# A change to a kernel

A Trainium2 kernel in raw Bass. Each change is traced through the code before it is run; then its result is given, and at the end why.

## The inputs

From the reference program:

~~~python
D_MODEL = 1024
BATCH = 1
SEQ = 1024
DEPTH = 1
EPS = 1e-6
D_CONV = D_MODEL // 2
CONV_K = 3
HEAD_DIM = 64
N_HEADS = (D_MODEL // 2) // HEAD_DIM
N_KV_HEADS = 2
GQA_GROUP = N_HEADS // N_KV_HEADS
D_ATTN = N_HEADS * HEAD_DIM
D_KV = N_KV_HEADS * HEAD_DIM
WINDOW = 128
BLK = 128
D_MIX = D_CONV + D_ATTN
D_IN_PROJ = 3 * D_CONV + D_ATTN + 2 * D_KV
N_EXPERTS = 64
TOP_K = 8
N_GROUPS = 8
TOPK_GROUPS = 4
D_EXPERT = D_MODEL // 4
ROUTED_SCALE = 2.5
MOE_BLK = 128
kernel_name = "hymba_conv_swa_sink_alibi_moe_block"
_drawn_inputs = setup_inputs
def setup_inputs(seed: int = 0) -> dict:
    key = jax.random.key(seed)
    ks = jax.random.split(key, 20)
    f32 = jnp.float32
    nrm = lambda k, shape, scale: jax.random.normal(k, shape, f32) * scale
    gain = lambda k, shape: 1.0 + 0.02 * jax.random.normal(k, shape, f32)
    L = DEPTH
    return {
        "x": jax.random.normal(ks[0], (BATCH, SEQ, D_MODEL), f32),
        "mix_norm_w": gain(ks[1], (L, D_MODEL)),
        "w_in": nrm(ks[2], (L, D_MODEL, D_IN_PROJ), D_MODEL ** -0.5),
        "conv_w": nrm(ks[3], (L, CONV_K, D_CONV), CONV_K ** -0.5),
        "q_norm_w": gain(ks[4], (L, HEAD_DIM)),
        "k_norm_w": gain(ks[5], (L, HEAD_DIM)),
        "sinks": nrm(ks[6], (L, N_HEADS), 0.5),
        "conv_out_norm_w": gain(ks[7], (L, D_CONV)),
        "attn_out_norm_w": gain(ks[8], (L, D_ATTN)),
        "w_out": nrm(ks[9], (L, D_MIX, D_MODEL), D_MIX ** -0.5),
        "ffn_norm_w": gain(ks[10], (L, D_MODEL)),
        "w_router": nrm(ks[11], (L, D_MODEL, N_EXPERTS), D_MODEL ** -0.5),
        "router_bias": nrm(ks[12], (L, N_EXPERTS), 0.01),
        "w_exp_gate": nrm(ks[13], (L, N_EXPERTS, D_MODEL, D_EXPERT), D_MODEL ** -0.5),
        "w_exp_up": nrm(ks[14], (L, N_EXPERTS, D_MODEL, D_EXPERT), D_MODEL ** -0.5),
        "w_exp_down": nrm(ks[15], (L, N_EXPERTS, D_EXPERT, D_MODEL), D_EXPERT ** -0.5),
        "w_sh_gate": nrm(ks[16], (L, D_MODEL, D_EXPERT), D_MODEL ** -0.5),
        "w_sh_up": nrm(ks[17], (L, D_MODEL, D_EXPERT), D_MODEL ** -0.5),
        "w_sh_down": nrm(ks[18], (L, D_EXPERT, D_MODEL), D_EXPERT ** -0.5),
    }
def setup_inputs(seed=0):
    import zlib
    import numpy as np
    out = dict(_drawn_inputs(seed))
    spreads = {}
    factors = {}
    for name, (base, spread) in spreads.items():
        noise = np.random.default_rng([zlib.crc32(name.encode()), seed]).standard_normal(out[name].shape)
        drawn = base * np.exp(spread * noise) if base else spread * noise
        out[name] = __import__('jax').numpy.asarray(drawn.astype(out[name].dtype))
    for name, factor in factors.items():
        out[name] = (out[name] * factor).astype(out[name].dtype)
    return out
~~~

## The kernel

This version passes the check below. Parts that the changes do not touch are left out, as marked.

~~~python
from contextlib import ExitStack
import concourse.bass as bass
from concourse import mybir
F32 = mybir.dt.float32
BF16 = mybir.dt.bfloat16
I32 = mybir.dt.int32
ALU = mybir.AluOpType
ACT = mybir.ActivationFunctionType
AX = mybir.AxisListType
P = 128
EPS = 1e-6
BIG = 1e30
# ... lines 13 to 15 left out
        self.t, self.par, self.buf, self.use = t, t % 2, (t + 1) % 3, t // 3 + 1
        self.rows = slice(t * P, (t + 1) * P)
def hymba_moe(nc, x, mix_norm_w, w_in, conv_w, q_norm_w, k_norm_w, sinks, conv_out_norm_w, attn_out_norm_w,
              w_out, ffn_norm_w, w_router, router_bias, w_exp_gate, w_exp_up, w_exp_down, w_sh_gate, w_sh_up,
              w_sh_down, out):
    S, D = x.shape[1], x.shape[2]
    DC = conv_w.shape[2]
    HD = q_norm_w.shape[1]
    NH = sinks.shape[1]
# ... lines 25 to 27 left out
    NKV = DKV // HD
    HP = NH // NKV
# ... lines 30 to 33 left out
    NT = S // P
    KT = D // P
    FT = FE // P
    assert NT == 8 and KT == 8 and NKV == 2 and DC == DA == 512 and FT == 2
    HB = P // 2
    JMAX = S * TOPK // P + NE // 2
    JT = JMAX + 6
# ... lines 41 to 43 left out
    NSH = NT - 2
# ... lines 45 to 50 left out
    with ExitStack() as ctx:
        def sb(name, shape, dt=F32):
            return ctx.enter_context(nc.sbuf_tensor(name, shape, dt))
        def sem(name):
            return ctx.enter_context(nc.semaphore(name))
        u_dram = nc.dram_tensor("u_dram", [S + 2, DC], F32).ap()
        xn_dram = nc.dram_tensor("xn_dram", [S, D], F32).ap()
        xnT_dram = nc.dram_tensor("xnT_dram", [S, D], F32).ap()
        x1_dram = nc.dram_tensor("x1_dram", [S, D], F32).ap()
        table = nc.dram_tensor("slot_table", [NE * ROW, 2], F32).ap()
        psP = ctx.enter_context(nc.psum_tensor("psP", [P, 2, 512], F32))
        psT = ctx.enter_context(nc.psum_tensor("psT", [P, 8, 128], F32))
        psW = ctx.enter_context(nc.psum_tensor("psW", [P, 4, 512], F32))
# ... lines 64 to 81 left out
        convw = sb("convw", [P, 3, DC])
        ffnw = sb("ffnw", [P, D])
# ... lines 84 to 86 left out
        one_col = sb("one_col", [P, 1])
        AREA = 14 * 1024
        area = sb("area", [P, AREA])
# ... lines 90 to 96 left out
        pT = cut(NH * 2 * P).rearrange("p (h k) -> p h k", k=P)
        xn = cut(D)
        uT = cut(D).rearrange("p (k n) -> p k n", k=KT)
        yT = xnT = cut(D).rearrange("p (k n) -> p k n", k=KT)
# ... lines 101 to 105 left out
        setup = pT.rearrange("p h k -> p (h k)")
# ... lines 107 to 115 left out
        qT = sb("qT", [P, HP, P])
        kT = sb("kT", [P, 2, P])
        junk = sb("junk", [P, D], BF16)
        dsq = qn = sb("dsq", [P, DA])
        st_x = sb("st_x", [P, 3])
        st_q = sb("st_q", [P, 3, NH + NKV])
        st_s = sb("st_s", [P, 8, NH])
# ... lines 123 to 149 left out
        xg = cut(2 * D).rearrange("p (b n) -> p b n", b=2)
        cut(D)
        ysb = cut(2 * D).rearrange("p (b n) -> p b n", b=2)
# ... lines 153 to 155 left out
        tab_i = cut(JT).bitcast(I32)
        tab_w = cut(JT)
        tabB_i = cut(JT)[0:HB, :].bitcast(I32)
        gu_b = [gu0.rearrange("p m (k f) -> p m k f", k=KT), gu1.rearrange("p m (k f) -> p m k f", k=KT)]
        dn_b = wts[:, NSLOT * SLOTW:NSLOT * SLOTW + FT * D]
        sg, hh = dsq[:, 0:FE], dsq[:, FE:2 * FE]
# ... lines 162 to 168 stand in the diff
        jend_col = sb("jend_col", [NE, 1])
        ended = sb("ended", [NE, 2 * JT], BF16)
        ring_i = sb("ring_i", [P, JT + 1], I32)
# ... lines 172 to 190 left out
        x1_st = [sem(f"x1_st{b}") for b in range(2)]
# ... lines 192 to 194 left out
        s_txn = sem("txn")
        s_tqk = sem("tqk")
# ... lines 197 to 202 stand in the diff
        s_logits = sem("logits")
        s_position = sem("position")
# ... lines 205 to 208 left out
        s_exps = sem("exps")
        s_pT_ready = sem("pT_ready")
        s_o_norm = sem("o_norm")
# ... lines 212 to 222 left out
        s_xn_ready = sem("xn_ready")
# ... lines 224 to 230 left out
        s_n_jobs = sem("n_jobs_ready")
# ... lines 232 to 235 left out
        s_tab = sem("tab")
        s_sc_tab = sem("sc_tab")
        s_xg_t = sem("xg_t")
        s_gu = sem("gu")
        s_silu = sem("silu")
# ... lines 241 to 243 left out
        s_down = sem("down")
# ... lines 245 to 259 left out
        g_ld = [sem(f"g_ld{b}") for b in range(2)]
# ... lines 261 to 279 left out
        TB, TL = tiles[-2:]
        def shared_place(j):
            return xT_shared[j], r_ld[j]
        def pair_counts(eng, c):
            return (eng.value_load(n_jobs[0:1, 2 + c:3 + c], min_val=MIN_JOBS // 2 - c, max_val=JMAX // 2),
                    eng.value_load(n_jobs[0:1, 4 + c:5 + c], min_val=MIN_JOBS // 4 - c, max_val=JMAX // 4))
        def routed_jobs(eng, c, jobs, counts=None):
# ... lines 287 to 305 left out
        def _(sp):
# ... lines 307 to 332 left out
            def store_xnT(T):
                sp.wait_ge(s_xnT_ready, T.t + 1)
                sp.dma_start(xnT_dram[T.rows, :], xnT.rearrange("p k n -> p (k n)")).then_inc(s_xnT_st, 16)
            shift_u(tiles[0])
            def step(T, N, NN, B):
# ... lines 338 to 341 left out
                if B and NN:
                    sp.wait_ge(x1_st[B.par], (B.t // 2 + 1) * 16)
                    sp.wait_ge(s_xn_ready, T.t * 3)
# ... lines 345 to 347 left out
                if B:
                    store_xnT(B)
# ... lines 350 to 354 left out
            def load_dn(slot, down):
                w = wts[:, slot * SLOTW + 2 * GUW:(slot + 1) * SLOTW]
                sp.dma_start(w, down.rearrange("(p k) f -> p (k f)", k=FT)).then_inc(dn_ld[slot], 16)
            def load_w(slot, gate, up, down):
                load_gu(slot, gate, up)
                load_dn(slot, down)
            def shared_xT(j):
                buf, ld = shared_place(j)
                sp.dma_start(buf.rearrange("p k n -> p (k n)"), xnT_dram[j * P:(j + 1) * P, :]).then_inc(ld, 16)
# ... lines 364 to 368 left out
            shared_xT(0)
            load_w(0, w_sh_gate[0], w_sh_up[0], w_sh_down[0])
            sp.wait_ge(s_conv, 6 * NT)
# ... lines 372 to 380 stand in the diff
            shared_xT(3)
            shared_xT(4)
            store_xnT(TB)
            sp.wait_ge(s_xnT_st, 16 * (NT - 1))
# ... lines 385 to 392 stand in the diff
            sp.wait_ge(s_xnT_st, 16 * NT)
            sp.wait_ge(s_xn_ready, 3 * NT)
            shared_xT(7)
            for j in range(3, NSH - 1):
                shared_out(j)
            def expert(w, e):
                return w[0, bass.ds(e, 1)].rearrange("a k f -> (a k) f")
# ... lines 400 to 402 left out
            sp.wait_ge(s_n_jobs, 4)
            with sp.Fori(0, (NE - NSLOT) // NSLOT) as i:
                for k in range(NSLOT):
                    e = i * NSLOT + NSLOT + k
                    slot = (k + 1) % NSLOT
                    ended_at = sp.value_load(jend_i[0:1, bass.ds(e - NSLOT, 1)], min_val=0, max_val=JMAX)
                    sp.wait_ge(s_gu, ended_at + NSH)
# ... lines 410 to 413 left out
            sp.wait_ge(s_gu, ended_at + NSH)
# ... lines 415 to 433 left out
        def _(pool):
# ... lines 435 to 476 left out
            nc.gpsimd.iota(eo_i, pattern=[[S, NE]], base=0, channel_multiplier=0).then_inc(s_const_pool, 1)
            nc.gpsimd.iota(tok_i[:, :, :], pattern=[[P, NT], [0, 8]], base=0, channel_multiplier=1) \
                .then_inc(s_const_pool, 1)
            def store(T):
                pool.wait_ge(s_xn_ready, (T.t + 1) * 3)
                pool.dma_start(xn_dram[T.rows, :], xn).then_inc(s_xn_st, 16)
                pool.dma_start(x1_dram[T.rows, :], x_sb[:, T.buf]).then_inc(x1_st[T.par], 16)
            def rsqrt_qk(T):
                rsqrt(st_q[:, 2, :], st_q[:, 1, :], NH + NKV, s_qk_norm, T.t * 8 + 5)
            def rsqrt_yc(T):
                rsqrt(st_y[:, 2, 0:1], st_y[:, 1, 0:1], 1, s_yc_rms, T.t * 2 + 1)
            def rsqrt_ya(T):
                rsqrt(st_y[:, 2, 1:2], st_y[:, 1, 1:2], 1, s_ya_rms, T.t * 2 + 1)
            def rsqrt_xn(T):
                rsqrt(st_n[:, 2:3], st_n[:, 1:2], 1, s_xn_ready, T.t * 3 + 1)
            def scatter_slots(t):
# ... lines 493 to 497 left out
                for j in range(8):
                    n = t * 8 + j
                    pool.indirect_dma_start(out=table[:, :],
                                            out_offset=bass.IndirectOffsetOnAxis(ap=slot_i[:, n:n + 1], axis=0),
                                            in_=pay[:, t, j, :], in_offset=None).then_inc(s_sc_tab, 16)
# ... lines 503 to 505 left out
            def step(T, N, NN, B):
                if B:
                    rsqrt_xn(B)
                    store(B)
                if T.t >= 2:
                    scatter_slots(T.t - 2)
                rsqrt_ya(T)
# ... lines 513 to 516 left out
                if N:
                    rsqrt_yc(N)
# ... lines 519 to 526 stand in the diff
            scatter_slots(NT - 1)
            pool.wait_ge(s_sc_tab, 16 * NT * 8)
            pool.wait_ge(s_jobrow, 4)
            for b in range(2):
                pool.indirect_dma_start(out=tabT[0:JMAX, b * HB:(b + 1) * HB, :].rearrange("p j c -> p (j c)"),
                                        out_offset=None, in_=table.rearrange("(r j) c -> r (j c)", j=HB),
# ... lines 533 to 546 stand in the diff
                pool.wait_ge(s_idx_cp, copies + 2)
                pool.wait_ge(s_y_ready, j + 1)
                for b in range(2):
                    pool.wait_ge(sh_st[b], 8 * NSH)
                for b in range(2):
                    r = slice(b * HB, (b + 1) * HB)
                    pool.wait_ge(s_added[b], (j - NSH) * 16)
                    carry(pool)
                    pool.indirect_dma_start(out=(out2, x1_dram)[b][:, :],
# ... lines 556 to 577 stand in the diff
            for b in range(2):
                pool.wait_ge(s_added[b], n * 16)
# ... lines 580 to 586 left out
        def _(pe):
# ... lines 588 to 596 left out
            def project(T, g, ks=range(KT)):
# ... lines 598 to 604 left out
                for k in ks:
                    i = mm(psP[:, bank, 0:n], uT[:, k, :], w_in_sb[:, k, c0:c0 + n], k == 0, k == KT - 1)
                if KT - 1 in ks:
                    i.then_inc(s_proj, 1)
            def t_qk(T):
                pe.wait_ge(s_qk_norm, (T.t + 1) * 8)
                for hp in range(HP):
                    nc.tensor.transpose(psW[:, 0, hp * P:(hp + 1) * P], qn[:, hp * P:(hp + 1) * P], ident[:, :])
                nc.tensor.transpose(psP[:, (NGR * T.t + 4) % 2, 2 * P:3 * P], kn[:, :], ident[:, :]).then_inc(s_tqk, 1)
            def scores(T):
# ... lines 615 to 619 left out
                for hp in range(HP):
                    for half in range(0 if T.t else 1, 2):
                        for kv in range(NKV):
                            r = slice(kv * HD, (kv + 1) * HD)
                            h = kv * HP + hp
# ... lines 625 to 647 stand in the diff
                if T.t:
                    pe.wait_ge(s_xnT_ready, T.t)
# ... lines 650 to 661 left out
            def t_xn(T):
                pe.wait_ge(s_xn_ready, (T.t + 1) * 3)
                for k in range(KT):
                    i = nc.tensor.transpose(psT[:, k, :], xn[:, k * P:(k + 1) * P], ident[:, :])
                i.then_inc(s_txn, 1)
            def router(T):
                pe.wait_ge(s_xnT_ready, T.t + 1)
                for k in range(KT):
                    i = mm(psW[:, 1, 0:NE], xnT[:, k, :], wr[:, k, :], k == 0, k == KT - 1)
                i.then_inc(s_logits, 1)
# ... lines 672 to 676 left out
            def step(T, N, NN, B):
                first = B is None
                if N:
                    project(N, 0, range(0, 6 if first else KT))
                if first:
# ... lines 682 to 686 left out
                if first:
# ... lines 688 to 691 left out
                if B:
                    t_xn(B)
                if B and N:
                    project(N, 2)
                t_p(T, first)
                if B and N:
                    project(N, 3, range(0, 3))
                if first:
                    project(N, 3, range(3, 5))
                p_v(T, first)
                if B:
                    router(B)
                if N:
                    project(N, 3, range(5 if first else 3, KT))
# ... lines 706 to 719 left out
            def t_job(j, par, nth):
                pe.wait_ge(g_ld[par], nth * 16)
                if not (isinstance(j, int) and j == NSH):
                    pe.wait_ge(s_xT_ready, j - NSH)
                for k in range(KT):
                    i = nc.tensor.transpose(psT[:, k, :], xg[:, par, k * P:(k + 1) * P], ident[:, :])
                i.then_inc(s_xg_t, 1)
            def gate_up_late(t, ks):
# ... lines 728 to 735 left out
                if KT - 1 in ks:
                    i.then_inc(s_gu, 1)
# ... lines 738 to 754 left out
            def gate_up(j, ks=range(KT)):
                buf, ld = shared_place(j)
                if 0 in ks:
                    pe.wait_ge(ld, 16)
                    if j >= 2:
                        pe.wait_ge(s_hT_ready, j - 1)
                w = wts[:, 0:2 * GUW].rearrange("p (m k f) -> p m k f", m=2, k=KT)
                for k in ks:
                    i = mm(psP[:, j % 2, :].rearrange("p (m f) -> p m f", m=2), buf[:, k, :], w[:, :, k, :], k == 0,
                           k == KT - 1)
                if KT - 1 in ks:
                    i.then_inc(s_gu, 1)
            def gate_up_halves(j, par, w0):
# ... lines 768 to 770 left out
                w = wts[:, bass.ds(w0, 2 * GUW)].rearrange("p (m k f) -> p m k f", m=2, k=KT)
                for k in range(KT):
                    mm(psP[0:HB, par, :].rearrange("p (m f) -> p m f", m=2), xT[par][:, k, 0:HB], w[:, :, k, :], k == 0,
                       k == KT - 1)
                    i = mm(psP[HB:P, par, :].rearrange("p (m f) -> p m f", m=2), xT[par][:, k, HB:P], gu_b[par][:, :, k, :],
                           k == 0, k == KT - 1)
                i.then_inc(s_gu, 1)
            def t_h(j, to):
                pe.wait_ge(s_h_ready, j + 1)
                for f in range(FT):
                    i = nc.tensor.transpose(to[:, f * P:(f + 1) * P], hh[:, f * P:(f + 1) * P], ident[:, :])
                i.then_inc(s_th, 1)
            def down(j, ns=(0, 1)):
                if 0 in ns:
                    pe.wait_ge(s_hT_ready, j + 1)
                    pe.wait_ge(dn_ld[0], 16)
                    if j >= 1:
                        pe.wait_ge(s_y_ready, j)
                for n in ns:
                    for f in range(FT):
                        o = 2 * GUW + f * D + n * 512
                        i = mm(psW[:, 2 + n, :], hT[(j + 1) % 2][:, f, :], wts[:, o:o + 512], f == 0, f == FT - 1)
                if 1 in ns:
                    i.then_inc(s_down, 1)
            def down_halves(j, w0):
# ... lines 796 to 798 left out
                for n in range(2):
                    for f in range(FT):
                        o = f * D + n * 512
                        mm(psW[0:HB, 2 + n, :], hT[0][:, f, 0:HB], wts[:, bass.ds(w0 + (2 * GUW + o), 512)], f == 0,
# ... lines 803 to 813 left out
            pe.wait_ge(s_proj_out, NT * NGR)
            pe.wait_ge(gu_ld[0], 32)
# ... lines 816 to 876 stand in the diff
                    r = i * 2 + k
                    was = pe.value_load(ring_i[0:1, bass.ds(r, 1)], min_val=0, max_val=NE)
                    now = pe.value_load(ring_i[0:1, bass.ds(r + 1, 1)], min_val=1, max_val=NE)
                    gate_up_halves(r + NSH, k, (now % NSLOT) * SLOTW)
                    down_halves(r + NSH - 1, (was % NSLOT) * SLOTW)
                    t_job(r + NSH + 2, k, i + 2)
                    t_h(r + NSH, psW[:, 0, :])
            routed_jobs(pe, 0, jobs, counts)
            n = pe.value_load(n_jobs[0:1, 0:1], min_val=MIN_JOBS, max_val=JMAX)
            last = pe.value_load(ring_i[0:1, bass.ds(n, 1)], min_val=0, max_val=NE)
# ... lines 887 to 896 left out
        def _(act):
            A = nc.scalar.activation
            def x_square(T):
                act.wait_ge(x_ld[T.buf], T.use * 16)
                A(junk[:, :], x_sb[:, T.buf], ACT.Square, accum_out=st_x[:, 0:1]).then_inc(s_x_sq, 1)
            def read_group(T, g):
# ... lines 903 to 905 left out
                if name == "kv":
                    dst = kv_sb[:, T.par, :]
                if g == 0:
                    act.wait_ge(s_x_rms, (T.t + 1) * 2)
                if T.t:
# ... lines 911 to 919 left out
                    if name == "kv":
                        act.wait_ge(s_pv, T.t)
                act.wait_ge(s_proj, T.t * NGR + g + 1)
                A(dst, psP[:, bank, 0:n], ACT.Copy, scale=st_x[:, 2:3]).then_inc(s_proj_out, 1)
            def read_qk(T):
# ... lines 925 to 927 left out
                A(qT.rearrange("p h n -> p (h n)"), psW[:, 0, :], ACT.Copy, scale=qw[:, 0:1]).then_inc(s_qkT, 1)
                A(kT[:, T.par, :], psP[:, (NGR * T.t + 4) % 2, 2 * P:3 * P], ACT.Copy, scale=kw[:, 0:1]).then_inc(s_qkT, 1)
            def exps(T, first):
                a = P if first else 0
                act.wait_ge(s_soft, (T.t + 1) * 5)
                for h in range(NH):
                    A(s_sb[:, h, a:2 * P], s_sb[:, h, a:2 * P], ACT.Exp, bias=st_s[:, 2, h:h + 1],
                      accum_out=st_s[:, 4, h:h + 1]).then_inc(s_exps, 1)
                A(st_s[:, 5, :], st_s[:, 3, :], ACT.Exp).then_inc(s_exps, 1)
            def read_p(T, first):
                act.wait_ge(s_pt, T.t + 1)
                if first:
                    act.wait_ge(s_init_st, 32)
                    act.wait_ge(s_const_dve, CD + 3 + NH)
                    A(pT[:, :, :].rearrange("p (h a) k -> p h a k", a=2)[:, :, 1, :],
                      psW[:, :, :].rearrange("p b (a c k) -> p (b a) c k", a=2, c=2)[:, :, 1, :], ACT.Copy) \
                        .then_inc(s_pT_ready, 1)
                else:
                    act.wait_ge(s_pv, T.t)
                    A(pT.rearrange("p h k -> p (h k)"), psW[:, :, :].rearrange("p b n -> p (b n)"), ACT.Copy) \
                        .then_inc(s_pT_ready, 1)
            def y_conv_square(T):
                act.wait_ge(s_conv, (T.t + 1) * 6)
                A(junk[:, 0:DC], y_conv, ACT.Square, accum_out=st_y[:, 0, 0:1]).then_inc(s_yc_sq, 1)
            def y_conv_scale(T):
                act.wait_ge(s_yc_rms, (T.t + 1) * 2)
                A(y_conv, y_conv, ACT.Copy, scale=st_y[:, 2, 0:1]).then_inc(s_yc_scaled, 1)
            def y_attn_square(T):
                act.wait_ge(s_o_norm, (T.t + 1) * 3)
                A(junk[:, DC:2 * DC], y_attn, ACT.Square, accum_out=st_y[:, 0, 1:2]).then_inc(s_ya_sq, 1)
            def y_attn_scale(T):
                act.wait_ge(s_ya_rms, (T.t + 1) * 2)
                A(y_attn, y_attn, ACT.Copy, scale=st_y[:, 2, 1:2]).then_inc(s_ya_scaled, 1)
            def x1_square(T):
                act.wait_ge(s_x1_ready, T.t + 1)
                A(junk[:, :], x_sb[:, T.buf], ACT.Square, accum_out=st_n[:, 0:1]).then_inc(s_x1_sq, 1)
            def read_xn(T):
                act.wait_ge(s_txn, T.t + 1)
                act.wait_ge(s_outproj, T.t + 1)
                A(xnT, psT[:, :, :], ACT.Copy).then_inc(s_xnT_ready, 1)
            def sigmoid(T):
                act.wait_ge(s_logits, T.t + 1)
                act.wait_ge(s_yT_ready, T.t + 1)
                A(sc[:, :], psW[:, 1, 0:NE], ACT.Sigmoid).then_inc(s_sigm, 1)
            def step(T, N, NN, B):
                first = B is None
                if B:
                    x1_square(B)
                if N:
                    read_group(N, 0)
                if first:
# ... lines 979 to 981 left out
                exps(T, first)
                if B and N:
                    read_group(N, 1)
                if B:
                    read_xn(B)
                if N:
                    read_group(N, 2)
                read_p(T, first)
                y_attn_square(T)
                if B:
                    sigmoid(B)
                y_attn_scale(T)
# ... lines 994 to 1009 left out
            def silu(j, par):
                act.wait_ge(s_gu, j + 1)
                if not (isinstance(j, int) and j == 0):
                    act.wait_ge(s_h_ready, j)
                A(sg, psP[:, par, 0:FE], ACT.Silu).then_inc(s_silu, 1)
            def read_h(j):
                act.wait_ge(s_th, j + 1)
                if isinstance(j, int) and j < NSH:
                    if j >= 2:
                        act.wait_ge(s_down, j - 1)
                    A(hT[(j + 1) % 2].rearrange("p f n -> p (f n)"), psP[:, j % 2, 0:FE], ACT.Copy).then_inc(s_hT_ready, 1)
                else:
                    act.wait_ge(s_down, j)
                    A(hT[0].rearrange("p f n -> p (f n)"), psW[:, 0, 0:FE], ACT.Copy).then_inc(s_hT_ready, 1)
            def read_y(j, par, static):
# ... lines 1025 to 1029 left out
                    act.wait_ge(s_added[0], (j - (NSH + 1)) * 16)
                    act.wait_ge(s_added[1], (j - (NSH + 1)) * 16)
                A(ysb[:, par], psW[:, 2:4, :].rearrange("p a n -> p (a n)"), ACT.Copy).then_inc(s_y_ready, 1)
# ... lines 1033 to 1051 stand in the diff
            read_h(NSH - 1)
            act.wait_ge(s_n_jobs, 4)
            n_less_2 = act.value_load(n_jobs[0:1, 1:2], min_val=MIN_JOBS - 2, max_val=JMAX - 2)
            silu(NSH, 0)
            read_h(NSH)
            silu(NSH + 1, 1)
            read_y(NSH, 0, True)
            read_h(NSH + 1)
            def jobs(i, ks):
                for k in ks:
                    j = i * 2 + (NSH + 2 + k)
                    silu(j, k)
                    read_y(j - 1, 1 - k, False)
                    read_h(j)
# ... lines 1066 to 1070 left out
            for t in range(NLATE):
                silu(n_less_2 + (NSH + 2 + t), t)
                act.wait_ge(s_th, n_less_2 + (NSH + 3 + t))
                act.wait_ge(s_down, n_less_2 + (NSH + 1 + t))
                A(hT[(t + 1) % 2].rearrange("p f n -> p (f n)"), psP[:, t, 0:FE], ACT.Copy).then_inc(s_hT_ready, 1)
        @block.vector
        def _(dve):
# ... lines 1078 to 1080 left out
            def constants():
                dve.wait_ge(s_const_pool, 15)
                V.memset(one_col[:, :], 1.0).then_inc(s_const_dve, 1)
                V.memset(zrow[:, :], 0.0).then_inc(s_const_dve, 1)
                V.memset(msum[:, 0, :], 0.0).then_inc(s_const_dve, 1)
                V.memset(tabT[:, :, 0], float(S)).then_inc(s_const_dve, 1)
# ... lines 1087 to 1091 left out
                V.tensor_scalar(eo_bf[32:33, :], eo_i[32:33, :], float(ROW - S) / S, None, ALU.mult) \
# ... lines 1093 to 1104 left out
                for h in range(NH):
                    V.scalar_tensor_tensor(out=bias[:, h, :], in0=dist, scalar=-(2.0 ** (-8.0 * (h + 1) / NH)),
                                           in1=far, op0=ALU.mult, op1=ALU.add).then_inc(s_const_dve, 1)
                dve.wait_ge(s_const_dve, CD + 3 + NH)
                dve.wait_ge(s_const_ld, 16 * N_CONST)
            def x_rms(T):
                dve.wait_ge(s_x_sq, T.t + 1)
                mean_eps(st_x[:, 1:2], st_x[:, 0:1], D, s_x_rms)
# ... lines 1113 to 1121 left out
            def conv(T):
# ... lines 1123 to 1125 left out
                V.tensor_tensor(u2, u2, convw[:, 0, :], ALU.mult).then_inc(s_conv, 1)
                V.tensor_tensor(u1, u1, convw[:, 1, :], ALU.mult).then_inc(s_conv, 1)
# ... lines 1128 to 1130 left out
                V.tensor_tensor(u1, u_sb, convw[:, 2, :], ALU.mult).then_inc(s_conv, 1)
# ... lines 1132 to 1142 left out
            def qk_norm(T):
# ... lines 1144 to 1150 left out
                V.tensor_reduce(st_q[:, 0, 0:NH], dsq[:, :].rearrange("p (h d) -> p h d", h=NH), AX.X, ALU.add) \
# ... lines 1152 to 1155 left out
                V.tensor_reduce(st_q[:, 0, NH:NH + NKV], dsq[:, 0:DKV].rearrange("p (h d) -> p h d", h=NKV), AX.X,
# ... lines 1157 to 1160 left out
                V.tensor_tensor(qn.rearrange("p (h v d) -> p v h d", h=HP, v=NKV),
                                q_sb.rearrange("p (v h d) -> p v h d", h=HP, v=NKV),
                                bc(st_q[:, 2, 0:NH].rearrange("p (v h) -> p v h", v=NKV).unsqueeze(3),
                                   [P, NKV, HP, HD]), ALU.mult).then_inc(s_qk_norm, 1)
                V.tensor_tensor(kn[:, :].rearrange("p (h d) -> p h d", h=NKV), k.rearrange("p (h d) -> p h d", h=NKV),
                                bc(st_q[:, 2, NH:NH + NKV].unsqueeze(2), [P, NKV, HD]), ALU.mult) \
                 .then_inc(s_qk_norm, 1)
            def soft_a(T, first):
                a = P if first else 0
                dve.wait_ge(s_scores, T.t + 1)
                if not first:
                    dve.wait_ge(s_pt, T.t)
# ... lines 1173 to 1176 left out
            def soft_b(T, first):
                a = P if first else 0
# ... lines 1179 to 1186 left out
            def o_norm(T):
                b = T.t * 3
                dve.wait_ge(s_exps, (T.t + 1) * 9)
                V.tensor_tensor(st_s[:, 6, :], st_s[:, 4, :], st_s[:, 5, :], ALU.add).then_inc(s_o_norm, 1)
                dve.wait_ge(s_o_norm, b + 1)
                V.reciprocal(st_s[:, 7, :], st_s[:, 6, :]).then_inc(s_o_norm, 1)
                dve.wait_ge(s_o_norm, b + 2)
                dve.wait_ge(s_pv, T.t + 1)
                if T.t:
                    dve.wait_ge(s_ty, T.t)
                V.tensor_tensor(y_attn.rearrange("p (h d) -> p h d", h=NH),
                                psW[:, 0, :].rearrange("p (h d) -> p h d", h=NH),
                                bc(st_s[:, 7, :].unsqueeze(2), [P, NH, HD]), ALU.mult).then_inc(s_o_norm, 1)
# ... lines 1200 to 1207 left out
                V.tensor_tensor(yT, psT[:, :, :], bc(outw[:, :].unsqueeze(2), [P, KT, P]), ALU.mult) \
                 .then_inc(s_yT_ready, 1)
            def x1_add(T):
# ... lines 1211 to 1222 stand in the diff
                                       in1=ffnw[:, :].rearrange("t (p k) -> t p k", k=KT), op0=ALU.mult,
                                       op1=ALU.mult).then_inc(s_xn_ready, 1)
# ... lines 1225 to 1281 left out
                                ALU.add).then_inc(s_slots, 1)
            def step(T, N, NN, B):
# ... lines 1284 to 1290 stand in the diff
                    u_mul(N)
                    conv(N)
                o_norm(T)
                y_attn_rms(T)
                if B:
                    route(B)
# ... lines 1297 to 1301 left out
                if B:
                    read_pos(B)
# ... lines 1304 to 1307 left out
                if B:
                    slots(B)
# ... lines 1310 to 1322 left out
            def read_xT(j, par):
                dve.wait_ge(s_xg_t, j - (NSH - 1))
                dve.wait_ge(s_gu, j - 1)
                V.tensor_copy(xT[par], psT[:, :, :]).then_inc(s_xT_ready, 1)
            def h_mul(j, par, w):
                dve.wait_ge(s_silu, j + 1)
                if not (isinstance(j, int) and j == 0):
                    dve.wait_ge(s_th, j)
                V.scalar_tensor_tensor(out=hh.rearrange("t (f p) -> t p f", f=FT),
                                       in0=sg.rearrange("t (p f) -> t p f", f=FT), scalar=w,
                                       in1=psP[:, par, FE:2 * FE].rearrange("t (p f) -> t p f", f=FT),
                                       op0=ALU.mult, op1=ALU.mult).then_inc(s_h_ready, 1)
            front(step)
            def read_tab():
                dve.wait_ge(s_tab_t, 1)
                V.tensor_copy(tab_i, psW[:, 1, 0:JT]).then_inc(s_tab, 1)
                V.tensor_copy(tab_w, psW[:, 1, P:P + JT]).then_inc(s_tab, 1)
                V.tensor_copy(tabB_i, psW[0:HB, 1, 2 * P:2 * P + JT]).then_inc(s_tab, 1)
            def read_shared(j, par):
                dve.wait_ge(s_down, j + 1)
                if j >= 2:
                    dve.wait_ge(sh_st[par], 16 * (j // 2))
                V.tensor_copy(ysb[:, par], psW[:, 2:4, :].rearrange("p a n -> p (a n)")).then_inc(s_y_ready, 1)
# ... lines 1346 to 1349 left out
            def copy_gu(r, par):
                e = dve.value_load(ringB_i[0:1, bass.ds(r, 1)], min_val=1, max_val=NE)
                loaded(gu_ld, e, 32)
                V.tensor_copy(gu_b[par].rearrange("p m k f -> p m (k f)"),
                              wts[:, bass.ds((e % NSLOT) * SLOTW, 2 * GUW)].rearrange("p (m n) -> p m n", m=2)) \
                 .then_inc(s_gu_copy, 1)
            def copy_dn(r):
                e = dve.value_load(ringB_i[0:1, bass.ds(r, 1)], min_val=1, max_val=NE)
                dve.wait_ge(s_down, r + NSH)
# ... lines 1359 to 1379 stand in the diff
            dve.wait_ge(s_pre_pe, 1)
            V.tensor_scalar(cnt_i[:, 0:1], psW[0:NE, 1, 0:1], 1.0, float(HB - 1), ALU.max, ALU.add).then_inc(s_post, 1)
            dve.wait_ge(s_post, 1)
            V.tensor_scalar(cnt_i[:, 1:2], cnt_i[:, 0:1], 6, None, ALU.arith_shift_right).then_inc(s_post, 1)
            dve.wait_ge(s_post, 2)
# ... lines 1385 to 1390 stand in the diff
            dve.wait_ge(s_post_pe, 1)
            V.tensor_copy(jend_col[:, :], psW[0:NE, 0, 2 * NE:2 * NE + 1]).then_inc(s_post, 1)
# ... lines 1393 to 1400 stand in the diff
            dve.wait_ge(s_post, 9)
            V.tensor_scalar(jend_i[:, :], jend_f[:, :], 1, None, ALU.arith_shift_right).then_inc(s_post_pe, 1)
# ... lines 1403 to 1422 left out
            V.tensor_scalar(n_jobs[:, 2:4], n_jobs[:, 0:2], 1, None, ALU.arith_shift_right).then_inc(s_n_jobs, 1)
            V.tensor_scalar(n_jobs[:, 4:6], n_jobs[:, 0:2], 2, None, ALU.arith_shift_right).then_inc(s_n_jobs, 1)
            dve.wait_ge(s_n_jobs, 2)
            V.scalar_tensor_tensor(out=n_jobs[:, 6:8], in0=n_jobs[:, 4:6], scalar=-2.0, in1=n_jobs[:, 2:4],
                                   op0=ALU.mult, op1=ALU.add).then_inc(s_n_jobs, 1)
# ... lines 1428 to 1445 stand in the diff
            h_mul(NSH, 0, tab_w[:, 0:1])
            read_shared(NSH - 1, (NSH - 1) % 2)
            read_xT(NSH + 2, 0)
            copy_dn(0)
            copy_gu(2, 0)
            h_mul(NSH + 1, 1, tab_w[:, 1:2])
            read_xT(NSH + 3, 1)
            copy_dn(1)
            copy_gu(3, 1)
            def jobs(i, ks):
                for k in ks:
                    r = i * 2 + (2 + k)
                    h_mul(r + NSH, k, tab_w[:, bass.ds(r, 1)])
                    copy_dn(r)
                    read_xT(r + (NSH + 2), k)
# ... lines 1461 to 1463 left out
            for t in range(NLATE):
                h_mul(less_2 + (NSH + 2 + t), t, one_col[:, 0:1])
# ... lines 1466 to 1492 left out
~~~

## The check

Each version is built for the chip and then run in the instruction-level simulator with its race detector on. The run must end, and the outputs must be finite and agree with the reference within bounds. A version can fail by a data race, a semaphore race, a deadlock, NaN or inf, wrong values, a read of memory that it has not written, or a refusal by the build. The simulator fills memory that was never written with NaN and refuses most reads of bytes that still belong to an earlier tile.

## Change 1, to the kernel above

~~~diff
--- before.py
+++ after.py
@@ -162,7 +162,7 @@
         xT = [bias[:, b * (NH // 2):(b + 1) * (NH // 2), :].rearrange("p h (a n) -> p (h a) n", n=P) for b in range(2)]
         xT_shared = [uT] + [area[:, o:o + D].rearrange("p (k n) -> p k n", k=KT) for o in (gates_at, gates_at + 2 * DC)] + \
             [xT[1], xT[0]] + [w.rearrange("p (k n) -> p k n", k=KT) for w in
-                              (area[:, 0:D], convw[:, :, :].rearrange("p a n -> p (a n)")[:, 0:D], ffnw[:, :])]
+                              (area[:, 2 * D:3 * D], convw[:, :, :].rearrange("p a n -> p (a n)")[:, 0:D], ffnw[:, :])]
         ab = area[:, 5 * D:5 * D + 2 * NLATE * D].rearrange("p (t c n) -> p t c n", t=NLATE, c=2)
         cnt_i = sb("cnt_i", [NE, 2], I32)
         nb_row = sb("nb_row", [NE, P], BF16)
@@ -197,6 +197,8 @@
         s_ty = sem("ty")
         s_scores = sem("scores")
         s_pt = sem("pt")
+        s_pt_half = sem("pt_half")
+        s_pT_half = sem("pT_half")
         s_pv = sem("pv")
         s_proj = sem("proj")
         s_proj_out = sem("proj_out")
@@ -372,9 +374,6 @@
             sp.wait_ge(s_qk_norm, 8 * NT)
             shared_xT(1)
             shared_xT(2)
-            sp.wait_ge(x1_st[1], 16 * 3)
-            sp.wait_ge(s_xn_ready, 3 * (NT - 2))
-            shared_xT(5)
             load_w(1, w_exp_gate[0, 0], w_exp_up[0, 0], w_exp_down[0, 0])
             load_w(2, w_exp_gate[0, 1], w_exp_up[0, 1], w_exp_down[0, 1])
             sp.wait_ge(s_soft, 5 * (NT - 1) + 1)
@@ -385,8 +384,11 @@
             shared_xT(6)
             sp.wait_ge(s_x1_ready, NT)
             load_w(3, w_exp_gate[0, 2], w_exp_up[0, 2], w_exp_down[0, 2])
+            sp.wait_ge(x1_st[TL.par], (TL.t // 2 + 1) * 16)
+            sp.wait_ge(s_xn_ready, 3 * NT)
+            shared_xT(5)
+            store_xnT(TL)
             shared_out(0)
-            store_xnT(TL)
             shared_out(1)
             shared_out(2)
             sp.wait_ge(s_sc_tab, 16 * NT * 8)
@@ -519,8 +521,8 @@
             front(step)
             rsqrt_xn(TB)
             store(TB)
+            rsqrt_ya(TL)
             scatter_slots(NT - 3)
-            rsqrt_ya(TL)
             rsqrt_xn(TL)
             store(TL)
             scatter_slots(NT - 2)
@@ -533,14 +535,19 @@
                                         in_offset=bass.IndirectOffsetOnAxis(ap=jobrow_i[:, b:b + 1], axis=0),
                                         bounds_check=NE * ROW // HB - 1, oob_is_err=False).then_inc(s_jobs_ld, 16)
             def gather(j, par, copies):
-                if not isinstance(j, int) or j >= NSH + 2:
-                    pool.wait_ge(s_xg_t, j - (NSH + 1))
+                pool.wait_ge(s_xg_t, j - (NSH + 1))
                 nc.gpsimd.tensor_copy(gidx[:, par:par + 1], tab_i[:, bass.ds(j - NSH, 1)]).then_inc(s_idx_cp, 1)
                 pool.wait_ge(s_idx_cp, copies + 1)
                 carry(pool)
                 pool.indirect_dma_start(out=xg[:, par], out_offset=None, in_=xn_dram[:, :],
                                         in_offset=bass.IndirectOffsetOnAxis(ap=gidx[:, par:par + 1], axis=0),
                                         bounds_check=S - 1, oob_is_err=False).then_inc(g_ld[par], 16)
+            def first_gather(r):
+                if r >= 2:
+                    pool.wait_ge(s_xg_t, r - 1)
+                pool.indirect_dma_start(out=xg[:, r % 2], out_offset=None, in_=xn_dram[:, :],
+                                        in_offset=bass.IndirectOffsetOnAxis(ap=tab_i[:, r:r + 1], axis=0),
+                                        bounds_check=S - 1, oob_is_err=False).then_inc(g_ld[r % 2], 16)
             def scatter(j, par, copies):
                 nc.gpsimd.tensor_copy(sidx[0][:, par:par + 1], tab_i[0:HB, bass.ds(j - NSH, 1)]).then_inc(s_idx_cp, 1)
                 nc.gpsimd.tensor_copy(sidx[1][:, par:par + 1], tabB_i[:, bass.ds(j - NSH, 1)]).then_inc(s_idx_cp, 1)
@@ -556,22 +563,20 @@
                                             out_offset=bass.IndirectOffsetOnAxis(ap=sidx[b][:, par:par + 1], axis=0),
                                             in_=ysb[r, par], in_offset=None, bounds_check=S - 1,
                                             oob_is_err=False, compute_op=ALU.add).then_inc(s_added[b], 16)
-            pool.wait_ge(s_tab, 3)
             pool.wait_ge(x1_st[0], 8 * NT)
             pool.wait_ge(x1_st[1], 8 * NT)
             pool.wait_ge(s_zero_st, 16)
-            pool.wait_ge(s_gu, NSH)
-            gather(NSH, 0, 0)
-            gather(NSH + 1, 1, 1)
-            gather(NSH + 2, 0, 2)
-            gather(NSH + 3, 1, 3)
+            pool.wait_ge(s_tab, 1)
+            for r in range(4):
+                first_gather(r)
+            pool.wait_ge(s_tab, 3)
             pool.wait_ge(s_n_jobs, 4)
             n = pool.value_load(n_jobs[0:1, 0:1], min_val=MIN_JOBS, max_val=JMAX)
             def jobs(i, ks):
                 for k in ks:
                     j = i * 2 + (NSH + k)
-                    gather(j + 4, k, i * 6 + (4 + 3 * k))
-                    scatter(j, k, i * 6 + (5 + 3 * k))
+                    gather(j + 4, k, i * 6 + 3 * k)
+                    scatter(j, k, i * 6 + (1 + 3 * k))
             routed_jobs(pool, 0, jobs)
             pool.wait_ge(g_ld[0], ((n + 5) // 2) * 16)
             pool.wait_ge(g_ld[1], ((n + 4) // 2) * 16)
@@ -625,23 +630,27 @@
                             o = psW[:, h // 2, ((h % 2) * 2 + half) * P:((h % 2) * 2 + half + 1) * P]
                             i = mm(o, qT[r, hp, :], kT[r, T.par if half else 1 - T.par, :], True, True)
                 i.then_inc(s_scores, 1)
-            def t_p(T, first):
-                pe.wait_ge(s_exps, (T.t + 1) * 9)
-                for h in range(NH):
+            def t_p(T, first, half=None):
+                pe.wait_ge(s_exps, (T.t + 1) * 9 if half is None else T.t * 9 + (half + 1) * HP)
+                for h in range(NH) if half is None else range(half * HP, (half + 1) * HP):
                     for half in range(1 if first else 0, 2):
                         n = h * 2 + half
                         i = nc.tensor.transpose(psW[:, n // 4, (n % 4) * P:(n % 4 + 1) * P],
                                                 s_sb[:, h, half * P:(half + 1) * P], ident[:, :])
-                i.then_inc(s_pt, 1)
-            def p_v(T, first):
-                pe.wait_ge(s_pT_ready, T.t + 1)
-                for h in range(NH):
+                i.then_inc(s_pt_half if half == 0 else s_pt, 1)
+            def p_v(T, first, half=None):
+                if half == 0:
+                    pe.wait_ge(s_pT_half, 1)
+                else:
+                    pe.wait_ge(s_pT_ready, T.t + 1)
+                for h in range(NH) if half is None else range(half * HP, (half + 1) * HP):
                     v = slice(DKV + (h // HP) * HD, DKV + (h // HP + 1) * HD)
                     o = psW[:, 0, h * HD:(h + 1) * HD]
                     if not first:
                         mm(o, pT[:, 2 * h, :], kv_sb[:, 1 - T.par, v], True, False)
                     i = mm(o, pT[:, 2 * h + 1, :], kv_sb[:, T.par, v], first, True)
-                i.then_inc(s_pv, 1)
+                if half != 0:
+                    i.then_inc(s_pv, 1)
             def t_y(T):
                 pe.wait_ge(s_yc_scaled, T.t + 1)
                 pe.wait_ge(s_ya_scaled, T.t + 1)
@@ -816,61 +825,65 @@
             gate_up(0, range(0, 2))
             scores(TL)
             gate_up(0, range(2, KT))
+            gate_up(1, range(0, 2))
             t_xn(TB)
-            gate_up(1, range(0, 6))
-            t_p(TL, False)
-            gate_up(1, range(6, KT))
-            p_v(TL, False)
+            t_p(TL, False, 0)
+            gate_up(1, range(2, 3))
+            t_p(TL, False, 1)
+            p_v(TL, False, 0)
+            p_v(TL, False, 1)
+            router(TB)
+            gate_up(1, range(3, 4))
             t_h(0, psP[:, 0, :])
-            router(TB)
-            t_h(1, psP[:, 1, :])
-            gate_up(2, range(0, 4))
             t_y(TL)
-            gate_up(2, range(4, 6))
+            gate_up(1, range(4, 6))
             out_project(TL, 0)
             position(TB)
             out_project(TL, 1)
+            gate_up(1, range(6, KT))
+            gate_up(2, range(0, 4))
+            t_xn(TL)
+            gate_up(2, range(4, 6))
+            router(TL)
             gate_up(2, range(6, KT))
+            t_h(1, psP[:, 1, :])
             pe.wait_ge(s_x1_ready, NT)
             down(0)
-            gate_up(3, range(0, 2))
-            t_xn(TL)
-            gate_up(3, range(2, 4))
-            router(TL)
-            gate_up(3, range(4, KT))
-            down(1, (0,))
-            t_h(2, psP[:, 0, :])
             position(TL)
-            down(1, (1,))
+            gate_up(3, range(0, 1))
             pe.wait_ge(s_pos_ready, NT)
             mm(psW[0:NE, 1, 0:1], msum[:, NT, :], ones_bf[:, 0:1], True, True).then_inc(s_pre_pe, 1)
-            gate_up(4, range(0, 4))
+            gate_up(3, range(1, 4))
             pe.wait_ge(s_post, 4)
             mm(psW[:, 0, 0:2 * NE], nb_row[:, :], upper_bf[:, :], True, True)
             mm(psW[0:NE, 0, 2 * NE:2 * NE + 1], upper_bf[:, NE:2 * NE], nb2[:, 1:2], True, True) \
                 .then_inc(s_post_pe, 1)
-            gate_up(4, range(4, KT))
+            gate_up(3, range(4, KT))
             pe.wait_ge(s_post, 6)
             mm(psW[:, 1, 0:2 * JT], ones_bf[0:NE, :], ended[:, :], True, True)
             mm(psW[0:JMAX, 1, 256:258], ended[:, 0:JMAX], nb2[:, :], True, True)
             mm(psW[0:JMAX, 1, 258:260], ended[:, JT:JT + JMAX], nb2[:, :], True, True).then_inc(s_post_pe, 1)
+            t_h(2, psP[:, 0, :])
+            down(1)
+            gate_up(4)
             t_h(3, psP[:, 1, :])
-            down(2)
-            gate_up(5, range(0, 3))
-            pe.wait_ge(s_n_jobs, 4)
-            counts = pair_counts(pe, 0)
-            gate_up(5, range(3, KT))
+            down(2, (0,))
             pe.wait_ge(s_jobs_ld, 32)
             pe.wait_ge(s_post_pe, 6)
             pe.wait_ge(s_jobrow, 4)
             for n, (j0, c) in enumerate(((0, 0), (0, 1), (HB, 0))):
                 i = nc.tensor.transpose(psW[:, 1, n * P:(n + 1) * P], tabT[:, j0:j0 + P, c], ident[:, :])
             i.then_inc(s_tab_t, 1)
+            down(2, (1,))
+            gate_up(5, range(0, 3))
+            pe.wait_ge(s_n_jobs, 4)
+            counts = pair_counts(pe, 0)
+            gate_up(5, range(3, KT))
             t_h(4, psP[:, 0, :])
             down(3)
+            t_job(NSH, 0, 1)
             t_h(5, psP[:, 1, :])
             down(4)
-            t_job(NSH, 0, 1)
             t_job(NSH + 1, 1, 1)
             def jobs(i, ks):
                 for k in ks:
@@ -1033,19 +1046,22 @@
             x1_square(TB)
             exps(TL, False)
             read_xn(TB)
-            read_p(TL, False)
+            act.wait_ge(s_pt, NT)
+            act.wait_ge(s_pv, NT - 1)
+            A(pT[:, NH:2 * NH, :].rearrange("p h k -> p (h k)"), psW[:, 2:4, :].rearrange("p b n -> p (b n)"),
+              ACT.Copy).then_inc(s_pT_ready, 1)
             act.wait_ge(s_tqk, NT)
             silu(0, 0)
-            silu(1, 1)
+            y_attn_square(TL)
+            y_attn_scale(TL)
             read_h(0)
-            y_attn_square(TL)
-            read_h(1)
-            y_attn_scale(TL)
             sigmoid(TB)
             x1_square(TL)
-            silu(2, 0)
+            silu(1, 1)
             read_xn(TL)
             sigmoid(TL)
+            read_h(1)
+            silu(2, 0)
             for j in range(3, NSH):
                 silu(j, j % 2)
                 read_h(j - 1)
@@ -1211,12 +1227,13 @@
                 dve.wait_ge(s_outproj, T.t + 1)
                 V.tensor_tensor(x_sb[:, T.buf], psW[:, 2:4, :].rearrange("p a n -> p (a n)"), x_sb[:, T.buf], ALU.add) \
                  .then_inc(s_x1_ready, 1)
-            def xn_make(T):
+            def xn_rms(T):
                 dve.wait_ge(s_x1_sq, T.t + 1)
                 if T.t:
                     dve.wait_ge(s_txn, T.t)
                     dve.wait_ge(s_xn_st, T.t * 16)
                 mean_eps(st_n[:, 1:2], st_n[:, 0:1], D, s_xn_ready)
+            def xn_scale(T):
                 dve.wait_ge(s_xn_ready, T.t * 3 + 2)
                 V.scalar_tensor_tensor(out=xn.rearrange("t (k p) -> t p k", k=KT),
                                        in0=x_sb[:, T.buf].rearrange("t (p k) -> t p k", k=KT), scalar=st_n[:, 2:3],
@@ -1284,7 +1301,8 @@
                 first = B is None
                 if B:
                     x1_add(B)
-                    xn_make(B)
+                    xn_rms(B)
+                    xn_scale(B)
                 soft_a(T, first)
                 soft_b(T, first)
                 if N:
@@ -1359,21 +1377,25 @@
                 loaded(dn_ld, e, 16)
                 V.tensor_copy(dn_b, wts[:, bass.ds((e % NSLOT) * SLOTW + 2 * GUW, FT * D)]).then_inc(s_dn_copy, 1)
             x1_add(TB)
-            xn_make(TB)
+            xn_rms(TB)
             soft_a(TL, False)
             soft_b(TL, False)
+            xn_scale(TB)
+            dve.wait_ge(s_pt_half, 1)
+            dve.wait_ge(s_pv, NT - 1)
+            V.tensor_copy(pT[:, 0:NH, :].rearrange("p h k -> p (h k)"), psW[:, 0:2, :].rearrange("p b n -> p (b n)")) \
+             .then_inc(s_pT_half, 1)
+            o_norm(TL)
             h_mul(0, 0, one_col[:, 0:1])
-            o_norm(TL)
-            h_mul(1, 1, one_col[:, 0:1])
             y_attn_rms(TL)
             read_yT(TL)
             route(TB)
             read_pos(TB)
             slots(TB)
             x1_add(TL)
-            xn_make(TL)
-            h_mul(2, 0, one_col[:, 0:1])
-            read_shared(0, 0)
+            xn_rms(TL)
+            xn_scale(TL)
+            h_mul(1, 1, one_col[:, 0:1])
             route(TL)
             read_pos(TL)
             slots(TL)
@@ -1385,6 +1407,8 @@
             V.tensor_copy(nb2[:, 1:2], cnt_i[:, 1:2]).then_inc(s_post, 1)
             dve.wait_ge(s_post, 3)
             V.tensor_copy(nb_row[:, :], bc(nb2[:, 1:2], [NE, P])).then_inc(s_post, 1)
+            h_mul(2, 0, one_col[:, 0:1])
+            read_shared(0, 0)
             dve.wait_ge(s_txn, NT)
             dve.wait_ge(x1_st[0], 8 * NT)
             dve.wait_ge(x1_st[1], 8 * NT)
@@ -1393,8 +1417,6 @@
             dve.wait_ge(s_post, 5)
             V.tensor_scalar(ended[:, :], iota_j[:, :], jend_col[:, 0:1], None, ALU.is_ge).then_inc(s_post, 1)
             V.tensor_copy(base, psW[:, 0, 0:2 * NE]).then_inc(s_post, 1)
-            h_mul(3, 1, one_col[:, 0:1])
-            read_shared(1, 1)
             V.memset(ring_i[:, 0:1], 0).then_inc(s_post, 1)
             dve.wait_ge(s_post, 8)
             V.tensor_scalar(jend_f[:, :], base[:, NE:2 * NE], 1.0, None, ALU.add).then_inc(s_post, 1)
@@ -1428,18 +1450,20 @@
             V.scalar_tensor_tensor(out=n_jobs[:, 8:10], in0=n_jobs[:, 2:4], scalar=-2.0, in1=n_jobs[:, 0:2],
                                    op0=ALU.mult, op1=ALU.add).then_inc(s_n_jobs, 1)
             dve.wait_ge(s_post_pe, 5)
-            h_mul(4, 0, one_col[:, 0:1])
-            read_shared(2, 0)
+            h_mul(3, 1, one_col[:, 0:1])
+            read_shared(1, 1)
             dve.wait_ge(dn_ld[0], 16)
             V.tensor_copy(dn_b, wts[:, 2 * GUW:2 * GUW + FT * D]).then_inc(s_dn_copy, 1)
             dve.wait_ge(s_gu, 3)
             dve.wait_ge(s_xnT_st, 16 * NT)
             copy_gu(0, 0)
+            h_mul(4, 0, one_col[:, 0:1])
+            read_tab()
+            read_shared(2, 0)
             h_mul(5, 1, one_col[:, 0:1])
-            read_tab()
             read_shared(3, 1)
+            read_xT(NSH, 0)
             read_shared(4, 0)
-            read_xT(NSH, 0)
             read_xT(NSH + 1, 1)
             dve.wait_ge(s_xn_st, 16 * NT)
             copy_gu(1, 1)
~~~

### Trace

1. Diff, in order.
- `xT_shared[5]` moves from `area[:, 0:D]` to `area[:, 2 * D:3 * D]`.
- Two new semaphores, `s_pt_half` and `s_pT_half`.
- sync: `shared_xT(5)` moves later, behind `x1_st[TL.par]` and `s_xn_ready` 24; `store_xnT(TL)` moves ahead of `shared_out(0)`.
- pool: `rsqrt_ya(TL)` moves before `scatter_slots(NT - 3)`; `first_gather` replaces four `gather` calls; the copy counts drop by 4; the wait `s_gu >= NSH` goes.
- tensor: `t_p` and `p_v` gain a parameter `half`; the tail is reordered.
- scalar: `read_p(TL)` becomes a copy of psW banks 2 and 3; silu and read_h are reordered.
- vector: `xn_make` splits in two; a new copy of psW banks 0 and 1 into `pT[:, 0:NH]`; h_mul, read_shared, read_tab and read_xT are reordered.

2. The new place of `xT_shared[5]`. The old waits were `x1_st[1]` 48 and `s_xn_ready` 18, which fit tile 5: buf (5+1)%3 = 0, par 1, third store of that parity. The new waits are `(7 // 2 + 1) * 16` = 64 and 24, for tile 7: buf (7+1)%3 = 2. If `x_sb` occupies the first 3D of `area`, the address and the waits move together. The cut of `x_sb` is left out, so the base is not confirmed; the pairing is consistent.

3. Pool counts. Before, four gathers made `s_idx_cp` 4 and the loop began at 4 + 3k. Now `first_gather` copies nothing and indexes with `tab_i[:, r:r + 1]`, so the loop begins at 0: i=0,k=0 gather waits for 1, and scatter passes 1 and waits for 3; k=1 gather passes 3 and waits for 4, scatter passes 4 and waits for 6; i=1,k=0 starts at 6. The counts agree.

For r=2 and r=3 `s_xg_t >= r - 1` is 1 and 2, as `j - (NSH + 1)` was for NSH+2 and NSH+3. In the loop j+4 is at least NSH+4, so the dropped conditional was always true there. `s_tab >= 1` covers the write of `tab_i`, the first copy in `read_tab`. Whether the removed `s_gu >= NSH` protected the bytes of `xg` depends on left-out cuts, so that point stays undecided.

4. `xn_rms` and `xn_scale`. The first keeps the waits on `s_txn` and `s_xn_st`; the second waits for `s_xn_ready >= T.t * 3 + 2`. For TB the softmax of TL lies between, and it needs `scores(TL)`, which the tensor engine issues before `t_xn(TB)`. No circle arises there.

5. `t_p` in halves. The lines are

`def t_p(T, first, half=None):`
`for h in range(NH) if half is None else range(half * HP, (half + 1) * HP):`
`for half in range(1 if first else 0, 2):`
`i.then_inc(s_pt_half if half == 0 else s_pt, 1)`

Question: does the parameter survive to the last line? The call `t_p(TL, False, 0)`, with HP = 4: the wait reads half = 0 and gives 7*9 + 4 = 67. The outer iterable is evaluated once, as range(0, 4), so h runs 0 to 3. The inner loop binds the same local name: half = 0, then 1, on each h. After h = 3 half is 1. The expression `s_pt_half if half == 0 else s_pt` therefore yields `s_pt`. The call for half 1 also ends with half = 1 and yields `s_pt`. In the loop calls with half = None the name also ends at 1, which gives `s_pt` as before.

So `s_pt` goes from 7 after the front to 8 with the first half and to 9 with the second, and `s_pt_half` stays 0.

6. Who else could raise `s_pt_half`? It is declared in this diff, so every use of it is in the diff: the declaration, the line above, and `dve.wait_ge(s_pt_half, 1)`. No other increment exists. The vector queue, after `xn_scale(TB)`, reaches that wait and cannot pass it. The copy behind it is the only one with `.then_inc(s_pT_half, 1)`.

On the tensor queue `p_v(TL, False, 0)` keeps its parameter, since its body does not rebind the name, and issues `pe.wait_ge(s_pT_half, 1)`. That wait never passes either. Behind it lie `p_v(TL, False, 1)`, the router, `t_h`, `out_project(TL, ...)` and everything to the end. The scalar engine then stops in `y_attn_square(TL)`, which needs `s_o_norm` 24 from the vector engine, or at an earlier wait. sync stops for lack of `s_x1_ready` 8. The run cannot end.

7. A second consequence. The scalar wait `act.wait_ge(s_pt, NT)` asks for 8, which the first half's increment now meets, while the second half's transposes write `psW[:, n // 4, ...]` for n = 8 to 15, banks 2 and 3, the very banks the scalar copy reads. The increment for 8 does not order those writes before the read. The Trainium skill's PSUM page makes two engines on one bank and quadrant at once a collision. In time the scalar engine first has the rest of the exps and `read_xn(TB)` to do, while the second half waits only for `s_exps` 71, the eighth exp; so an actual overlap depends on durations. The pair is unordered, and a detector could name it before the stall.

8. Remaining places. In `p_v` the half-1 wait `s_pT_ready >= 8` matches the eighth increment of the scalar engine, seven from the front and one here. The pT split fits: heads 0 to 3 use pT 0 to 7 (vector copy of banks 0 and 1), heads 4 to 7 use 8 to 15. Moved h_mul and silu keep the order of j on each engine: h_mul 0, 1, 2, 3, 4, 5, and silu likewise. In the tail `read_tab` stands between `h_mul(4)` and `read_shared(2, 0)`, and the tensor engine issues the table transposes between the halves of `down(2)`, in agreement.

9. Weighing. Steps 5 and 6 give a wait that no increment can ever meet, on every schedule. Step 7 gives an unordered PSUM pair that may be reported earlier, depending on timing and on when the detector speaks. The certain fault ranks first: the vector engine should stop at `dve.wait_ge(s_pt_half, 1)` and the tensor engine at `s_pT_half`, so the forecast is a deadlock, with a data race as the lesser alternative.

Verdict before the run: it deadlocks (chance of passing: 2 in 100).

### Result

The version failed with a data race.

~~~text
PsumBankConflict: PSUM bank conflict (core 0): PE WRITE(psW) and the earlier Activation READ(psW) both use PSUM bank 6, partitions 0-31, and nothing orders them: the earlier instruction is Activation instruction #194 and engine PE is only synchronized with Activation instructions through #191.
Prior Instruction I-4273 : ACT Activation wait:S[pv]>=7 out=[dt.float32@area_set+6144:[[14336, 128], [1, 1024]]] in=[dt.float32@psW_set+1024:[[2048, 128], [1, 1024]], 0, 1, 0] func=ActivationFunctionType.Copy  update:S[pT_ready]++1
Current Instruction I-2402 :  PE Matmult wait:S[exps]>=71 out=[dt.float32@psW_set+1024:[[2048, 128], [1, 128]]] in=[dt.float32@ident_set:[[128, 128], [1, 128]], dt.float32@area_set+4096:[[14336, 128], [1, 128]]] start_tensor_calc=True stop_tensor_calc=True is_transpose=True tile_size=(128, 128) tile_position=(0, 0) 
~~~

## Trying a fix

Steps 5 and 7 found this fault. The current I-2402 (`S[exps]>=71`, `psW_set+1024`) is the second half's first transpose; the prior I-4273, Activation #194 (`S[pv]>=7`), reads banks 2 and 3. PE knows Activation only through #191. The inner `half` must stop rebinding the parameter.

~~~diff
--- before.py
+++ after.py
@@ -634,8 +634,8 @@
                 pe.wait_ge(s_exps, (T.t + 1) * 9 if half is None else T.t * 9 + (half + 1) * HP)
                 for h in range(NH) if half is None else range(half * HP, (half + 1) * HP):
-                    for half in range(1 if first else 0, 2):
-                        n = h * 2 + half
+                    for side in range(1 if first else 0, 2):
+                        n = h * 2 + side
                         i = nc.tensor.transpose(psW[:, n // 4, (n % 4) * P:(n % 4 + 1) * P],
-                                                s_sb[:, h, half * P:(half + 1) * P], ident[:, :])
+                                                s_sb[:, h, side * P:(side + 1) * P], ident[:, :])
                 i.then_inc(s_pt_half if half == 0 else s_pt, 1)
             def p_v(T, first, half=None):
~~~

With `side` inside, the first half raises `s_pt_half` to 1 and only the second raises `s_pt` to 8, so the scalar copy follows every write to banks 2 and 3. The calls without a half still raise `s_pt`. `p_v` then gets `s_pT_half` 1 and `s_pT_ready` 8. The reordered tail now runs for the first time; its printed waits form no circle, but the left-out placements of `area` leave some risk of a hidden race. Chance of passing: 84 in 100.

The patched version passed the check.

The run confirms that the patched version passes; it was not run on a chip. Renaming the inner variable to `side` cures the fault, adds no wait, and gives up neither the split transposes nor the two copies by different engines. `p_v` needs no such change, since its body does not rebind `half`. The pass also answers the forecast's doubt about the left-out placements of `area`, as far as the check reaches.

## Why change 1 failed

A Python loop variable shares the function's scope, so it overwrites a parameter of the same name. An increment does not cover work issued after it on that engine: it must follow the last transpose into every bank that its waiter reads. Before the change one increment of `s_pt` followed the transposes of all heads, and `read_p` waited for it.

On a chip the copy may take banks not yet rewritten, and the Trainium skill's PSUM page makes two engines on one bank and quadrant at once an error with wrong data. The vector wait on `s_pt_half`, which nothing increments, would also hang the run; not run.

The trace in hindsight. Step 9 went wrong. Steps 5 to 7 found the rebinding, the early `s_pt` of 8 and the unordered pair, but step 9 ranked the stall first as "the certain fault". The missing order is just as certain: the second half waits only for an exp count, and no wait puts the scalar copy and those transposes in order. Step 9 let "depending on timing and on when the detector speaks" weaken this, though the check runs a race detector, and the message objects that "nothing orders them". Both sides of the pair can be issued without passing the vector wait on `s_pt_half` or the tensor wait on `s_pT_half`, so the report could precede the final stop.

To carry over. When a helper gains a parameter that picks a semaphore, check that no loop inside rebinds the name; and when one wrong increment both starves one wait and opens another early, look first for an unordered access that can be reached before the stall.
